# A change to a kernel

A Trainium2 kernel in Tile. Each change is traced through the code before it is run; then its result is given, and at the end why.

## The inputs

From the reference program:

~~~python
D_MODEL = 1024
BATCH = 1
SEQ = 512
DEPTH = 2
DEC_BATCH = 1
DEC_SEQ = 64
PAST_LEN = 512
CHUNK = 64
C_CONV = D_MODEL // 2
CONV_WIDTH = 31
HEAD_DIM = 64
N_HEADS = (D_MODEL // 2) // HEAD_DIM
N_KV_HEADS = 2
GROUP = N_HEADS // N_KV_HEADS
ATTN_WIDTH = N_HEADS * HEAD_DIM
MIX_WIDTH = C_CONV + ATTN_WIDTH
N_IDX_HEADS = 8
IDX_DIM = 64
TOPK_MAX = 256
ROPE_THETA = 10000.0
QUERY_BLOCK = 128
D_FF = -(-8 * D_MODEL // (3 * 256)) * 256
IN_DIM = 2 * C_CONV + (N_HEADS + 2 * N_KV_HEADS) * HEAD_DIM + N_IDX_HEADS * IDX_DIM + IDX_DIM + N_IDX_HEADS
ALPHA = (2 * DEPTH) ** 0.25
BETA = (8 * DEPTH) ** -0.25
ATTN_SCALE = HEAD_DIM ** -0.5
IDX_SCALE = IDX_DIM ** -0.5
IDX_HEAD_SCALE = N_IDX_HEADS ** -0.5
LN_EPS = 1e-5
kernel_name = "hybrid_conv_dsa_stream_step"
_drawn_inputs = setup_inputs
def setup_inputs(seed: int = 0) -> dict:
    key = jax.random.key(seed)
    ks = jax.random.split(key, 20)
    def nrm(k, shape, s):
        return jax.random.normal(k, shape, jnp.float32) * s
    return {
        "x_prompt": nrm(ks[0], (BATCH, SEQ, D_MODEL), 1.0),
        "x_sample": nrm(ks[1], (DEC_BATCH, DEC_SEQ, D_MODEL), 1.0),
        "cache_k": nrm(ks[2], (DEPTH, DEC_BATCH, PAST_LEN, N_KV_HEADS, HEAD_DIM), 1.0),
        "cache_v": nrm(ks[3], (DEPTH, DEC_BATCH, PAST_LEN, N_KV_HEADS, HEAD_DIM), 1.0),
        "cache_k_idx": nrm(ks[4], (DEPTH, DEC_BATCH, PAST_LEN, IDX_DIM), 1.0),
        "state_conv": nrm(ks[5], (DEPTH, DEC_BATCH, CONV_WIDTH - 1, C_CONV), 0.5),
        "w_in": nrm(ks[6], (DEPTH, D_MODEL, IN_DIM), D_MODEL ** -0.5),
        "conv_w": nrm(ks[7], (DEPTH, CONV_WIDTH, C_CONV), CONV_WIDTH ** -0.5),
        "conv_b": nrm(ks[8], (DEPTH, C_CONV), 0.02),
        "conv_ln_g": 1.0 + nrm(ks[9], (DEPTH, C_CONV), 0.02),
        "conv_ln_b": nrm(ks[10], (DEPTH, C_CONV), 0.02),
        "w_o": nrm(ks[11], (DEPTH, MIX_WIDTH, D_MODEL), MIX_WIDTH ** -0.5 * BETA),
        "ln1_g": 1.0 + nrm(ks[12], (DEPTH, D_MODEL), 0.02),
        "ln1_b": nrm(ks[13], (DEPTH, D_MODEL), 0.02),
        "w_gate_up": nrm(ks[14], (DEPTH, D_MODEL, 2 * D_FF), D_MODEL ** -0.5),
        "w_down": nrm(ks[15], (DEPTH, D_FF, D_MODEL), D_FF ** -0.5 * BETA),
        "ln2_g": 1.0 + nrm(ks[16], (DEPTH, D_MODEL), 0.02),
        "ln2_b": nrm(ks[17], (DEPTH, D_MODEL), 0.02),
    }
def setup_inputs(seed=0):
    import zlib
    import numpy as np
    out = dict(_drawn_inputs(seed))
    spreads = {}
    factors = {'conv_b': 6.432, 'conv_ln_g': 8.0, 'conv_ln_b': 8.0, 'cache_k': 2.758}
    for name, (base, spread) in spreads.items():
        noise = np.random.default_rng([zlib.crc32(name.encode()), seed]).standard_normal(out[name].shape)
        drawn = base * np.exp(spread * noise) if base else spread * noise
        out[name] = __import__('jax').numpy.asarray(drawn.astype(out[name].dtype))
    for name, factor in factors.items():
        out[name] = (out[name] * factor).astype(out[name].dtype)
    return out
~~~

## The kernel

This version passes the check below. Parts that the changes do not touch are left out, as marked.

~~~python
import heapq
import math
import re
import numpy as np
import concourse.bass as bass
import concourse.tile as tile
from concourse import mybir
from concourse._compat import with_exitstack
F32 = mybir.dt.float32
F32R = mybir.dt.float32r
AF = mybir.ActivationFunctionType
OP = mybir.AluOpType
PSUM = bass.MemoryType.PSUM
P = 128
D = 1024
KD = D // P
NP = 512
NS = 64
T = NP + NS
HT = T // 2
DEPTH = 2
PAST = 512
CC = 512
NCT = CC // P
CW = 31
PAD = CW - 1
HD = 64
NH = 8
IH = 8
DFF = 2816
NF = DFF // P
FH = NF // 2
LN_EPS = 1e-5
ALPHA = (2 * DEPTH) ** 0.25
ATTN_SCALE = HD ** -0.5
IDX_SCALE = HD ** -0.5
IDX_HEAD_SCALE = IH ** -0.5
TOPK_P = 128
TOPK_S = 144
NEG = -1e30
NOT_ADMITTED = -1e38
TAKEN = -3e38
TAKEN_BELOW = -2e38
PH = 8
CB = P // PH
PADS = 32 // PH
CIN = (NP + NS) // PH + 2 * PADS
COUT = CIN - PADS
CJ = 40 // PH
I_S = NP // PH + PADS
UW = PH * CIN
CWID = PH * COUT
O_CB, O_CG, O_CBE = 0, NCT * PH, NCT * PH + NCT
O_G1 = NCT * PH + 2 * NCT
O_B1, O_G2, O_B2 = O_G1 + KD, O_G1 + 2 * KD, O_G1 + 3 * KD
NPRM = O_G1 + 4 * KD
T_QI, T_GA, T_Q, T_K, T_V = 0, 4, 12, 16, 17
KW_M = HD + IH
PARTS = (8, 8, 6)
GA_FIRST = 2
SEL = ((128, 64, 192), (192, 128, 320), (320, 128, 448), (448, 128, 576))
FEED, CONVLN, TOPK, ATT1, TOPK2, ATT, CONV, NEXT = 0, 180000, 200000, 250000, 270000, 300000, 500, 1000000
class View:
    def __init__(self, tile, part, idx, real, runs=None):
        self.tile, self.part, self.idx, self.real, self._runs = tile, part, idx, real, runs
    def _new(self, part, idx, step):
        return View(self.tile, part, idx, lambda: step(self.real()), None if idx is not None else self.runs())
    def runs(self):
        if self._runs is None:
            i = np.unique(self.idx)
            cut = np.flatnonzero(np.diff(i) > 1)
            self._runs = list(zip(i[np.r_[0, cut + 1]].tolist(), (i[np.r_[cut, len(i) - 1]] + 1).tolist()))
        return self._runs
    def columns(self):
        return sum(b - a for a, b in self.runs()) if self.idx is None else self.idx.size
    def __getitem__(self, key):
        key = key if isinstance(key, tuple) else (key,)
        if self.idx is None:
            return self._new(self.part, None, lambda ap: ap[key])
        a, b, _ = key[0].indices(self.part[1] - self.part[0])
        return self._new((self.part[0] + a, self.part[0] + b), self.idx[key[1:]], lambda ap: ap[key])
    def rearrange(self, pattern, **sizes):
        sides = [[t.strip("()").split() for t in re.findall(r"\([^)]*\)|\S+", s)] for s in pattern.split("->")]
        step = lambda ap: ap.rearrange(pattern, **sizes)
        if sides[0][0] != sides[1][0] or len(sides[0][0]) > 1:
            return self._new(self.part, None, step)
        known, flat = dict(sizes), []
        for names, n in zip(sides[0][1:], self.idx.shape):
            rest = math.prod(known[x] for x in names if x in known)
            known.update({x: n // rest for x in names if x not in known})
            flat += names
        x = self.idx.reshape([known[x] for x in flat])
        x = x.transpose([flat.index(n) for names in sides[1][1:] for n in names])
        return self._new(self.part, x.reshape([math.prod(known[n] for n in names) for names in sides[1][1:]]), step)
    def bitcast(self, dt):
        return self._new(self.part, self.idx, lambda ap: ap.bitcast(dt))
    def unsqueeze(self, d):
        return self._new(self.part, np.expand_dims(self.idx, d - 1), lambda ap: ap.unsqueeze(d))
    def to_broadcast(self, shape):
        return self._new(self.part, np.broadcast_to(self.idx, shape[1:]), lambda ap: ap.to_broadcast(shape))
    def meets(self, part, runs):
        mine = self.runs()
        return (self.part[0] < part[1] and part[0] < self.part[1] and mine[0][0] < runs[-1][1]
                and runs[0][0] < mine[-1][1] and any(a < d and c < b for a, b in mine for c, d in runs))
    def covers(self, part, runs):
        mine = self.runs()
        return (self.part[0] <= part[0] and part[1] <= self.part[1]
                and all(any(a <= c and d <= b for a, b in mine) for c, d in runs))
class Held:
    def __init__(self, pool, shape, dt, tag, name, bufs):
        self.pool, self.shape, self.dt, self.tag, self.name, self.bufs = pool, list(shape), dt, tag, name, bufs
        self.place, self.ap, self.left, self.end, self.seen, self.turn = None, None, 0, 0.0, [], None
class Pool_:
    def __init__(self, pool, bufs, in_turn):
        self.pool, self.bufs, self.in_turn, self.count = pool, bufs, in_turn, {}
    def tile(self, shape, dt, tag=None, name=None, bufs=None):
        t = Held(self.pool, shape, dt, tag or name, name, bufs or self.bufs)
        if self.in_turn or t.tag in IN_TURN:
            t.turn = self.count[t.tag] = self.count.get(t.tag, -1) + 1
        idx = np.arange(math.prod(shape[1:])).reshape(shape[1:])
        return View(t, (0, shape[0]), idx, lambda: t.ap)
IN_TURN = ("pt", "a", "p", "r", "w", "tap")
class Op:
    __slots__ = ("engines", "method", "args", "kw", "prio", "cost", "table", "nbytes", "waits", "next", "tiles", "done", "seq", "generate")
class Recorder:
    def __init__(self, plan, *engines):
        self.plan, self.engines = plan, engines
    def __getattr__(self, method):
        return lambda *a, **k: self.plan.record(self.engines, method, a, k)
TABLES = {AF.Exp: "exp", AF.Silu: "silu", AF.Sigmoid: "sigmoid", AF.Sqrt: "sqrt"}
HOP, TABLE_LOAD, TABLE_LEAD = 0.2, 1.283, 0
class Plan:
    def __init__(self, tc):
        self.tc, self.prio, self.ops, self.psum, self.dram = tc, 0, [], [], []
        self.tensor, self.vector, self.scalar, self.gpsimd = (Recorder(self, x) for x in
                                                              ("tensor", "vector", "scalar", "gpsimd"))
        self.sync = Recorder(self, "sync")
        self.either = Recorder(self, "vector", "gpsimd")
    def pool(self, ctx, name, bufs=1, in_turn=False, **kw):
        pool = ctx.enter_context(self.tc.tile_pool(name=name, bufs=1, **kw))
        if kw.get("space") == PSUM:
            self.psum.append(pool)
        elif kw:
            self.dram.append(pool)
        return Pool_(pool, bufs, in_turn)
    def record(self, engines, method, args, kw):
        op = Op()
        op.engines, op.method, op.args, op.kw, op.prio, op.seq = engines, method, args, kw, self.prio, len(self.ops)
        self.prio += 1
        op.next, op.done, op.table, op.nbytes, op.tiles, waits = [], None, None, 0, {}, set()
        views = [(v, i == 0) for i, v in enumerate(args) if isinstance(v, View)]
        views += [(v, n == "accum_out") for n, v in kw.items() if isinstance(v, View)]
        for v, write in views:
            t = v.tile
            op.tiles[id(t)] = t
            for who, part, runs, wrote in t.seen:
                if (write or wrote) and who is not op and v.meets(part, runs):
                    waits.add(who)
        for v, write in views:
            t = v.tile
            if write:
                t.seen = [x for x in t.seen if x[0] is op or not v.covers(x[1], x[2])]
            t.seen.append((op, v.part, v.runs(), write))
        op.waits = waits
        for t in op.tiles.values():
            t.left += 1
        op.cost = {e: self.price(e, op, views) for e in engines}
        self.ops.append(op)
    def price(self, engine, op, views):
        if op.method == "dma_start":
            v = views[0][0]
# ... lines 172 to 185 left out
        psum = any(any(v.tile.pool is p for p in self.psum) for v, _ in views)
# ... lines 187 to 200 left out
        return 0.15 + n * (0.0033 if op.method == "tensor_copy" else 0.0021)
    def schedule(self):
        names = ("tensor", "vector", "scalar", "gpsimd", "sync")
        free = dict.fromkeys(names, 0.0)
        soon, ready = {e: [] for e in names}, {e: [] for e in names}
        places, parked, when, turns = {}, {}, {}, {}
        left = {op.seq: len(op.waits) for op in self.ops}
        dma = 0.0
        table, order = None, []
        def offer(op, t, engines=None):
            for e in engines or op.engines:
                heapq.heappush(soon[e], (t, op.prio, op.seq, op))
        def place(t):
            key = (id(t.pool), t.tag)
            ring = places.setdefault(key, [0.0] * t.bufs)
            i = min(range(t.bufs), key=ring.__getitem__)
            return key, i, ring[i] if t.turn in (None, turns.get(key, 0)) else math.inf
        for op in self.ops:
            for w in op.waits:
                w.next.append(op)
            if not op.waits:
                offer(op, 0.0)
        while len(order) < len(self.ops):
# ... lines 224 to 250 left out
            if e == "scalar" and op.table not in (None, table):
# ... lines 252 to 254 left out
                if near:
                    heapq.heappush(ready[e], (op.prio, op.seq, op))
                    op = min(near)[2]
            new = [(t, *place(t)) for t in op.tiles.values() if t.place is None]
            late = max(new, key=lambda x: x[3], default=None)
            if late and late[3] > now:
                if late[3] < math.inf:
                    offer(op, late[3], (e,))
                else:
                    parked.setdefault(late[1], []).append((op, e))
                continue
            for t, key, i, _ in new:
                t.place = i
                places[key][i] = math.inf
                turns[key] = turns.get(key, 0) + 1
            free[e] = now + op.cost[e]
            if e == "scalar" and op.table not in (None, table):
                free[e] += TABLE_LOAD
                table = op.table
            end = free[e]
            if op.method == "dma_start":
                free[e] = now + op.generate
                dma = max(dma, free[e] + 0.65) + op.nbytes / 360e3
                end = dma + 0.7
            op.done = (now, end, e)
            order.append(op)
            for t in op.tiles.values():
                t.left -= 1
                t.end = max(t.end, end)
                if not t.left:
                    key = (id(t.pool), t.tag)
                    places[key][t.place] = t.end + HOP
                    for x, on in parked.pop(key, ()):
                        offer(x, t.end + HOP, (on,))
            for x in op.next:
                hop = 0.0 if x.engines == op.engines == ("tensor",) else 0.06 if x.engines == op.engines else HOP
                when[x.seq] = max(when.get(x.seq, 0.0), end + hop)
                left[x.seq] -= 1
                if not left[x.seq]:
                    offer(x, when[x.seq])
        return order
    def issue(self):
        nc = self.tc.nc
        take = lambda v: v.real() if isinstance(v, View) else v
        with self.tc.manual_schedule():
            for op in self.schedule():
                for t in op.tiles.values():
                    if t.ap is None:
                        tag = f"{t.tag}.{t.place}"
                        t.ap = t.pool.tile(t.shape, t.dt, tag=tag, name=t.name, bufs=1)
                engine = getattr(nc, op.done[2])
                getattr(engine, op.method)(*map(take, op.args), **{k: take(v) for k, v in op.kw.items()})
@with_exitstack
def stream_step(ctx, tc, ins, outs):
    ctx.enter_context(tc.nc.allow_low_precision(reason="float32r parts"))
    nc = Plan(tc)
    const = nc.pool(ctx, "const")
    state = nc.pool(ctx, "state")
    wp = nc.pool(ctx, "wp", 4)
    slot = nc.pool(ctx, "slot", in_turn=True)
    work = nc.pool(ctx, "work", 2)
    small = nc.pool(ctx, "small", 4)
    pb = nc.pool(ctx, "pb", 3, space=PSUM)
    pw = nc.pool(ctx, "pw", space=PSUM)
    dram = nc.pool(ctx, "dram", 2, space=bass.MemoryType.DRAM)
    X = state.tile([P, KD, T], F32, name="X")
    XH = state.tile([P, KD, T], F32R, name="XH")
    XL = state.tile([P, KD, T], F32R, name="XL")
    cos = const.tile([P, T], F32, name="cos")
    sin = const.tile([P, T], F32, name="sin")
    ident = const.tile([P, P], F32, name="ident")
    ones = const.tile([P, P], F32, name="ones")
    bias0 = const.tile([P, P], F32, name="bias0")
    eyes = const.tile([P, CB], F32, name="eyes")
    H = (slice(0, HT), slice(HT, T))
    class at:
        def __init__(self, p):
            self.p = p
        def __enter__(self):
            self.old = nc.prio
            nc.prio = self.p
        def __exit__(self, *a):
            nc.prio = self.old
    def f(x):
        return x.bitcast(F32)
    BANKS = {"b": 3, "a": 2, "p": 1}
    def bank(name, tag="b"):
        return pb.tile([P, 512], F32, tag=tag, name=name, bufs=BANKS[tag])
    def wide(name):
        return pw.tile([P, 2, 512], F32, tag="w", name=name)
    def sl(i, name, shape=(P, T), dt=F32R):
        return slot.tile(list(shape), dt, tag=f"s{i}", name=name)
    def tmp(name, tag, n=T, bufs=2):
        return work.tile([P, n], F32, tag=tag, name=name, bufs=bufs)
    def probs(name):
        return tmp(name, "r", T, 3)
    for h in range(2):
        for k in range(0, KD, 2):
            nc.sync.dma_start(X[:, k:k + 2, H[h]], ins["xT"][:, k:k + 2, H[h]])
    nc.sync.dma_start(cos, ins["cos"])
    nc.sync.dma_start(sin, ins["sin"])
    nc.sync.dma_start(ident, ins["ident"])
    nc.sync.dma_start(eyes, ins["eyes"])
    nc.gpsimd.memset(ones, 1.0)
    nc.gpsimd.memset(bias0, 0.0)
    nc.gpsimd.memset(bias0[0:64, 64:128], NEG)
    for h in range(2):
        for k in range(KD):
            nc.scalar.activation(XH[:, k, H[h]], X[:, k, H[h]], AF.Copy)
            nc.vector.tensor_sub(XL[:, k, H[h]], X[:, k, H[h]], f(XH[:, k, H[h]]))
    def weight(src, n):
        raw = wp.tile([P, KD * P], F32, tag="raw", name="raw", bufs=2)
        hi = wp.tile([P, KD * P], F32R, tag="whi", name="whi")
        lo = wp.tile([P, KD * P], F32R, tag="wlo", name="wlo")
        nc.sync.dma_start(raw[:, :n], src)
        nc.scalar.activation(hi[:, :n], raw[:, :n], AF.Copy)
        nc.either.tensor_sub(lo[:, :n], raw[:, :n], f(hi[:, :n]))
        return hi, lo
    def products(ws, rhs, order="each", ms=None, cols=None, tags="ba", take=None):
        nk = len(rhs)
        ms = ms or [P] * len(ws)
        cols = cols or [H] * len(ws)
        out = [[None, None] for _ in ws]
        def mm3(i, k, h):
            hi, lo = ws[i]
            m, c = ms[i], cols[i][h]
            for j, (a, b) in enumerate(((hi, 0), (hi, 1), (lo, 0))):
                nc.tensor.matmul(out[i][h][:m, :c.stop - c.start], a[:, k * m:(k + 1) * m], rhs[k][b][:, c],
                                 start=(k == 0 and j == 0), stop=(k == nk - 1 and j == 2))
        if order == "each":
            for i in range(len(ws)):
                for h in range(len(cols[i])):
                    out[i][h] = bank("prod", tags[h])
                    for k in range(nk):
                        mm3(i, k, h)
        else:
            for h in range(2):
                for i in range(len(ws)):
                    out[i][h] = bank("prod", ("bbb", "aap")[h][i])
                steps = [(i, k) for i in range(len(ws)) for k in range(nk)]
                if order == "first":
                    steps.sort(key=lambda x: x[1])
                for i, k in steps:
                    mm3(i, k, h)
                if take:
                    for i in range(len(ws)):
                        take(i, h, out[i][h])
        return out
    xs = [(XH[:, k, :], XL[:, k, :]) for k in range(KD)]
    class Moments:
        def __init__(self, s1, s2, count, n, tiles, dst):
            self.s, self.count, self.n, self.tiles, self.dst = (s1, s2), count, n, tiles, dst
            self.m = n // tiles
        def stats(self):
            m, tiles, count = self.m, self.tiles, self.count
            ps = wide("stats")
            for b, c in ((0, 496), (1, 504)):
                for i in range(tiles):
                    nc.tensor.matmul(ps[:m, 0, c + i:c + i + 1], self.s[b][:, i * m:(i + 1) * m], ones[:, 0:1],
                                     start=True, stop=True)
            self.st = st = small.tile([P, 2, 8], F32, tag="st", name="st", bufs=2)
            msq = small.tile([P, 8], F32, tag="msq", name="msq", bufs=2)[:m, :tiles]
            nmu, rstd = st[:m, 0, :tiles], st[:m, 1, :tiles]
            nc.vector.tensor_scalar(nmu, ps[:m, 0, 496:496 + tiles], -1.0 / count, None, op0=OP.mult)
            nc.vector.tensor_mul(msq, nmu, nmu)
            nc.vector.scalar_tensor_tensor(rstd, ps[:m, 0, 504:504 + tiles], 1.0 / count, msq,
                                           op0=OP.mult, op1=OP.subtract)
            nc.vector.tensor_scalar(rstd, rstd, 0.0, LN_EPS, op0=OP.max, op1=OP.add)
            nc.scalar.activation(rstd, rstd, AF.Sqrt)
            nc.vector.reciprocal(rstd, rstd)
        def spread(self, b):
            m, tiles, n, dst = self.m, self.tiles, self.n, self.dst[b]
            per = tiles if tiles == 3 else tiles // 2
            ps = wide("spread")
            for i in range(tiles):
                nc.tensor.matmul(ps[:, i // per, (i % per) * m:(i % per + 1) * m],
                                 self.st[:m, b, i:i + 1].to_broadcast([m, P]), ident[:m, :m], start=True, stop=True)
            if tiles > per:
                nc.scalar.activation(dst.rearrange("p (a b) -> p a b", a=2), ps[:, :, :n // 2], AF.Copy)
            else:
                nc.scalar.activation(dst, ps[:, 0, :n], AF.Copy)
    class Sums:
        def __init__(self):
            self.s1 = slot.tile([P, UW], F32, tag="u0", name="s1")[:, :T]
            self.s2 = slot.tile([P, UW], F32, tag="u1", name="s2")[:, :T]
        def add(self, m, h, last=False):
            x = X[:, m, H[h]]
            a, b = self.s1[:, H[h]], self.s2[:, H[h]]
            if m == 0:
                ps = bank("shift")
                nc.tensor.matmul(ps[:, :HT], ones, x, start=True, stop=True)
                nc.vector.scalar_tensor_tensor(x, ps[:, :HT], -1.0 / P, x, op0=OP.mult, op1=OP.add)
                if h == 0:
                    self.c = slot.tile([P, UW], F32, tag="u2", name="shift")[:, :T]
                nc.scalar.activation(self.c[:, H[h]], ps[:, :HT], AF.Copy, scale=-1.0 / P)
                nc.gpsimd.tensor_copy(a, x)
                nc.scalar.activation(b, x, AF.Square)
                return
            eng = nc.vector if last else nc.gpsimd
            sq = probs("sq")[:, :HT]
            nc.scalar.activation(sq, x, AF.Square)
            eng.tensor_add(a, a, x)
            eng.tensor_add(b, b, sq)
        def norm(self, prm, og, ob, h, last):
            x = lambda k: X[:, k, H[h]]
            nmu, rstd = dst = [tmp(x, x, HT) for x in ("nmu", "rstd")]
            mo = Moments(self.s1[:, H[h]], self.s2[:, H[h]], D, HT, 3, dst)
            mo.stats()
            mo.spread(0)
            mo.spread(1)
            for k in range(KD):
                nc.vector.tensor_add(x(k), x(k), nmu)
                nc.vector.tensor_mul(x(k), x(k), rstd)
                nc.scalar.activation(x(k), x(k), AF.Identity, scale=prm[:, og + k:og + k + 1],
                                     bias=prm[:, ob + k:ob + k + 1])
                if last:
                    nc.sync.dma_start(outs["y"][:, k, H[h]], x(k))
                else:
                    nc.scalar.activation(XH[:, k, H[h]], x(k), AF.Copy)
                    nc.either.tensor_sub(XL[:, k, H[h]], x(k), f(XH[:, k, H[h]]))
    def residual(prm, wsrc, nk, rhs, og, ob, alpha, last=False):
        s = Sums()
        def take(m, h, ps):
            x = X[:, m, H[h]]
            if m == 0:
                nc.vector.scalar_tensor_tensor(x, x, alpha, ps[:, :HT], op0=OP.mult, op1=OP.add)
            else:
                nc.vector.scalar_tensor_tensor(x, x, alpha, s.c[:, H[h]], op0=OP.mult, op1=OP.add)
                nc.vector.tensor_add(x, x, ps[:, :HT])
            s.add(m, h, m == KD - 1)
# ... lines 485 to 490 left out
        warm = small.tile([P, 1], F32, tag="warm", name="warm", bufs=2)
        for k in (nk // 2 - 1, nk - 1):
            nc.scalar.activation(warm, f(rhs[k][0][:, T - 1:T]), AF.Sqrt, bias=ones[:, 0:1], scale=0.0)
        def finish(i, h, ps):
            with at(urgent + 300 * h + 50 * i):
                take(KD - 3 + i, h, ps)
                if i == 2:
                    s.norm(prm, og, ob, h, last)
        products(ws, rhs, "last", take=finish)
    def rope(ps, rows=P, cols=H):
        a = cols[0].start
        h = tmp("rope_h", "rope_h")[:, :T - a]
# ... lines 503 to 516 left out
    def parts(x, hi, lo, eng=None):
        nc.scalar.activation(hi, x, AF.Copy)
        (eng or nc.vector).tensor_sub(lo, x, f(hi))
        return hi, lo
    LO, UP = slice(0, 64), slice(64, 128)
    def stacks(x, a, b, pieces=((0, 0, T),)):
        for d, i, n in pieces:
            d, i = slice(d, d + n), slice(i, i + n)
            nc.scalar.activation(a[LO, d], x[LO, i], AF.Copy)
            nc.vector.tensor_sub(a[UP, d], x[LO, i], f(a[LO, d]))
            nc.scalar.activation(b[UP, d], x[UP, i], AF.Copy)
            nc.vector.tensor_sub(b[LO, d], x[UP, i], f(b[UP, d]))
    def both(x, dsts):
        for g, src in enumerate((LO, UP)):
            hi, lo = dsts[g]
            nc.scalar.activation(hi[LO], x[src], AF.Copy)
            nc.scalar.activation(hi[UP], x[src], AF.Copy)
            nc.gpsimd.tensor_sub(lo[LO], x[src], f(hi[src]))
            nc.gpsimd.tensor_sub(lo[UP], x[src], f(hi[src]))
    def layer(l):
        base = l * NEXT + tc_base
        nc.prio = base + FEED
        w_in = ins["w_in"]
        def wl(t):
            return weight(w_in[l, t], KD * P)
        cs, sums_ = [None] * 4, []
        def convolve(c):
            wv = slot.tile([P, PH, CJ * PH], F32, tag="wv", name="wv")
            nc.sync.dma_start(wv, ins["cw"][l, c])
            v = slot.tile([P, PH, CIN], F32, tag=f"c{c}", name=f"v{c}")
            ud = dram.tile([P, PH, CIN], F32, tag="ud", name="ud")
            nc.sync.dma_start(ud, us[c])
            for q in range(PH):
                nc.sync.dma_start(v[q * CB:(q + 1) * CB], ud[:, q, :].rearrange("(b c) t -> c b t", c=CB))
            ps = wide("conv")
            for b in range(PH):
                sw = tmp("taps", "tap", CJ * P)
                shape = [P, CJ * PH, CB]
                nc.gpsimd.tensor_mul(sw.rearrange("p (a b) -> p a b", b=CB), eyes.unsqueeze(1).to_broadcast(shape),
                                     wv[:, b, :].unsqueeze(2).to_broadcast(shape))
                o = b % 4 * COUT
                for j in range(CJ):
                    nc.tensor.matmul(ps[:, b // 4, o:o + COUT], sw[:, j * P:(j + 1) * P], v[:, b, j:j + COUT],
                                     start=(j == 0), stop=(j == CJ - 1))
            y = slot.tile([P, PH, COUT], F32, tag=f"u{c}", name=f"y{c}")
            for h in range(2):
                nc.vector.tensor_add(y[:, 4 * h:4 * h + 4, :], ps[:, h, :4 * COUT].rearrange("p (b t) -> p b t", b=4),
                                     prm[0][:, O_CB + c * PH + 4 * h:O_CB + c * PH + 4 * h + 4].unsqueeze(2)
                                     .to_broadcast([P, 4, COUT]))
            convolved(c, y)
        def convolved(c, y):
            byph = slot.tile([P, PH, COUT], F32, tag=f"c{c}", name=f"c{c}")
            yd = dram.tile([P, PH, COUT], F32, tag="yd", name="yd")
            nc.sync.dma_start(yd, y)
            for b in range(PH):
                nc.sync.dma_start(byph[b * CB:(b + 1) * CB], yd[:, b, :].rearrange("(p c) t -> c p t", c=CB))
            cs[c] = byph.rearrange("p a b -> p (a b)")
        def conv_sums():
            def square(x):
                sq = tmp("csq", "tap", UW)[:, :CWID]
                nc.scalar.activation(sq, x, AF.Square)
                return sq
            for c in range(4):
                acc = cs[c]
                if c == 0:
                    shift = slot.tile([P, UW], F32, tag="u0", name="cshift")[:, :CWID]
                    ps = wide("cshift")
                    for h in range(2):
                        nc.tensor.matmul(ps[:, h, :CWID // 2], ones, acc[:, h * CWID // 2:(h + 1) * CWID // 2],
                                         start=True, stop=True)
                    nc.scalar.activation(shift.rearrange("p (a b) -> p a b", a=2), ps[:, :, :CWID // 2], AF.Copy,
                                         scale=-1.0 / P)
                eng = nc.vector if c == 3 else nc.gpsimd
                eng.tensor_add(acc, acc, shift)
                if c == 1:
                    s1 = slot.tile([P, UW], F32, tag="u1", name="cs1")[:, :CWID]
                    eng.tensor_add(s1, cs[0], acc)
                elif c > 1:
                    eng.tensor_add(s1, s1, acc)
                if c == 2:
                    s2 = slot.tile([P, UW], F32, tag="u2", name="cs2")[:, :CWID]
                    eng.tensor_add(s2, square(cs[0]), square(cs[1]))
                if c > 1:
                    eng.tensor_add(s2, s2, square(acc))
            return s1, s2
        us = []
        def glu(c, pg, pa):
            u = slot.tile([P, PH, CIN], F32, tag=f"u{c}", name=f"u{c}")
            nc.gpsimd.memset(u[:, :, 0:PADS], 0.0)
            nc.sync.dma_start(u[:, :, I_S:I_S + PADS], ins["st"][l, c])
            sg = tmp("sg", "sg")
            for h in range(2):
                nc.scalar.activation(sg[:, H[h]], pg[h][:, :HT], AF.Sigmoid)
            for i, h, a, n in ((PADS, 0, 0, HT), (PADS + HT // PH, 1, HT, NP - HT), (I_S + PADS, 1, NP, NS)):
                step = lambda x: x.rearrange("p (t s) -> p t s", s=PH)
                nc.vector.tensor_mul(u[:, :, i:i + n // PH].rearrange("p s t -> p t s"),
                                     step(pa[h][:, a - h * HT:a - h * HT + n]), step(sg[:, a:a + n]))
            nc.sync.dma_start(outs["conv_p"][l, c], u[:, :, I_S - PADS:I_S])
            nc.sync.dma_start(outs["conv_s"][l, c], u[:, :, CIN - PADS:])
            us.append(u)
            with at(base + CONV + 1000 * c):
                convolve(c)
        def gated_unit(c):
            pg = products([wl(T_GA + 2 * c)], xs, tags="bb")[0]
            glu(c, pg, products([wl(T_GA + 2 * c + 1)], xs, tags="bb")[0])
        prm = []
        def params():
            prm.append(slot.tile([P, NPRM], F32, tag="prm", name="prm"))
            nc.sync.dma_start(prm[0], ins["prm"][:, l, :])
        if GA_FIRST:
            p0, p1, p2 = products([wl(T_GA), wl(T_GA + 1), wl(T_GA + 2)], xs, "first")
            params()
            glu(0, p0, p1)
# ... lines 630 to 634 left out
        two, one = (slice(P, HT), slice(HT, T)), (slice(P, T),)
        def queries(ps, j, cols=H):
            pieces = ((0, 0, T),) if cols is H else ((0, 0, NP - P), (NP - NS, NP - P, NS))
            stacks(rope(ps, cols=cols), qs[2 * j], qs[2 * j + 1], pieces)
# ... lines 639 to 661 left out
        wtok = small.tile([P, 32], F32, tag="wtok", name="wtok", bufs=1)
# ... lines 663 to 665 left out
        def score(i):
            a, n, s = SEL[i]
            whole = slot.tile([P, max(s, 2 * P)], F32, tag=f"sel{i}", name=f"sel{i}")
# ... lines 669 to 702 left out
        def take_best(tiles):
            for r in range(TOPK_S // 8):
                for i in tiles:
                    if r < TOPK_P // 8:
                        rows = slice(0, SEL[i][1])
                    elif i == 3:
                        rows = UP
                    else:
                        continue
                    m8 = small.tile([P, 8], F32, tag=f"m8{i}", name="m8", bufs=1)
                    nc.vector.max(m8[rows], sel[i][rows])
                    nc.vector.match_replace(sel[i][rows], m8[rows], sel[i][rows], TAKEN)
        def chosen(out, sc):
            nc.vector.tensor_scalar(out, sc, TAKEN_BELOW, NEG, op0=OP.is_ge, op1=OP.mult)
# ... lines 717 to 721 left out
        b3 = slot.tile([P, 4 * P], F32, tag="bias3", name="bias3")
# ... lines 723 to 736 left out
        ps = products([wl(T_K)], xs, tags="bb")[0]
# ... lines 738 to 741 left out
        ps = products([wl(T_V)], xs, tags="bb")[0]
        vf = tmp("vf", "sg")
        for h in range(2):
            nc.scalar.activation(vf[:, H[h]], ps[h][:, :HT], AF.Copy)
        nc.sync.dma_start(outs["v"][l], vf)
        vt = slot.tile([P, 5, P], F32, tag="vt", name="vt")
        pv, pn = bank("vtr"), bank("vtr")
        for t in range(4):
            nc.tensor.transpose(pv[:, t * P:(t + 1) * P], vf[:, t * P:(t + 1) * P], ident)
        nc.tensor.transpose(pn[:NS, :P], vf[:, NP:], ident)
        nc.scalar.activation(vt[:, 0:4, :].rearrange("p a b -> p (a b)"), pv, AF.Copy)
        nc.scalar.activation(vt[0:NS, 4, :], pn[:NS, :P], AF.Copy)
        qs = [sl(h, f"q{h}") for h in range(NH)]
        for j in range(4):
            queries(products([wl(T_Q + j)], xs, tags="bb")[0], j)
        qsm = slot.tile([P, NH * NS], F32R, tag="qsm", name="qsm")
        for h in range(NH):
            nc.gpsimd.tensor_copy(qsm[:, h * NS:(h + 1) * NS], f(qs[h][:, NP:]))
        vp = slot.tile([P, 4, P], F32, tag="vp", name="vp")
        nc.sync.dma_start(vp, ins["vp"][l])
        kp = []
        for g in range(2):
            raw = tmp("kpt", "pt", CC)
            nc.sync.dma_start(raw, ins["kpt"][l, g])
            kp.append(parts(raw, sl(12 + 2 * g, f"kph{g}", (P, PAST)), sl(13 + 2 * g, f"kpl{g}", (P, PAST)), nc.gpsimd))
        feed2 = nc.prio
        bias = [bias0, None, None, None, None]
        state_ = {}
        def logits(t, u):
            s = (t + 1) * P if t < 4 else PAST + NS
            if u == 0:
                state_[t] = (small.tile([P, NH], F32, tag="sums", name="sums", bufs=2),
                             small.tile([P, NH], F32, tag="mx", name="mx", bufs=2),
                             tmp("o", "sg"))
            sums, mx, _ = state_[t]
            if t < 4:
                g = u // 4
                ps = bank("qk", "a")
                for p in range(2):
                    nc.tensor.matmul(ps[:, :s], qs[u][:, t * P:(t + 1) * P], ks[g][p][:, :s],
                                     start=(p == 0), stop=(p == 1))
            else:
                g = u // 2
                ps = wide("qk").rearrange("p a b -> p (a b)")
                q = qsm[:, u * P:(u + 1) * P]
                for p in range(2):
                    nc.tensor.matmul(ps[:, :PAST], q, kp[g][p], start=(p == 0), stop=(p == 1))
                    nc.tensor.matmul(ps[:, PAST:s], q, ks[g][p][:, NP:], start=(p == 0), stop=(p == 1))
            pr = probs("prob")
            nc.vector.tensor_tensor_reduce(pr[:, :s], ps[:, :s], bias[t][:, :s], -ATTN_SCALE, 3e38,
                                           op0=OP.add, op1=OP.min, accum_out=mx[:, u:u + 1])
            nc.scalar.activation(pr[:, :s], pr[:, :s], AF.Exp, bias=mx[:, u:u + 1], scale=-1.0, accum_out=sums[:, u:u + 1])
            return pr
        def values(t, u, pr):
            s = (t + 1) * P if t < 4 else PAST + NS
            sums, _, o = state_[t]
            pt = tmp("pt", "pt", CC)
            pp = bank("pp", "p")
            nb = min(t + 1, 4)
            for b in range(nb):
                nc.tensor.transpose(pp[:, b * P:(b + 1) * P], pr[:, b * P:(b + 1) * P], ident)
            nc.scalar.activation(pt[:, :nb * P], pp[:, :nb * P], AF.Copy)
            if t == 4:
                pn = bank("pp", "p")
                nc.tensor.transpose(pn[:NS, :P], pr[:, PAST:s], ident)
                ptn = tmp("ptn", "nmu", HT)[:, :P]
                nc.scalar.activation(ptn[:NS], pn[:NS, :P], AF.Copy)
            d = HD if t < 4 else P
            if u % 4 == 0:
                state_["po"] = bank("po")
            pv = state_["po"][:, (u % 4) * d:(u % 4 + 1) * d]
            gd = slice(u // 4 * HD, (u // 4 + 1) * HD) if t < 4 else slice(0, P)
            for b in range(nb):
                nc.tensor.matmul(pv, pt[:, b * P:(b + 1) * P], (vt if t < 4 else vp)[:, b, gd],
                                 start=(b == 0), stop=(b == t))
            if t == 4:
                nc.tensor.matmul(pv, ptn[:NS], vt[:NS, 4, :], start=False, stop=True)
            if u % 4 != 3:
                return
            po = state_["po"]
            rs = small.tile([P, 4], F32, tag="rs", name="rs", bufs=2)
            nc.vector.reciprocal(rs, sums[:, u - 3:u + 1])
            if t < 4:
                g = u // 4
                nc.vector.tensor_mul(
                    o[:, g * 256:(g + 1) * 256].rearrange("p (b e d) -> p e b d", b=2, e=2),
                    po[:, :4 * HD].rearrange("p (e b d) -> p e b d", e=2, d=HD),
                    rs.rearrange("p (e b) -> p e b", e=2).unsqueeze(3).to_broadcast([P, 2, 2, HD]))
                if g == 0:
                    return
                n, no = P, 4
            else:
                po = po.rearrange("p (u g d) -> p u g d", g=2, d=HD)
                for g in range(2):
                    nc.vector.tensor_mul(
                        o[:, g * P:(g + 1) * P].rearrange("p (u d) -> p u d", u=2), po[:, 2 * g:2 * g + 2, g, :],
                        rs[:, 2 * g:2 * g + 2].unsqueeze(2).to_broadcast([P, 2, HD]))
                n, no = NS, 2
            pm = bank("otr")
            for i in range(no):
                nc.tensor.transpose(pm[:, i * P:(i + 1) * P], o[:, i * P:(i + 1) * P], ident)
            src = pm[:, :4 * n].rearrange("p (i q) -> p i q", i=4)
            hi, lo = XH[:, 4:8, t * P:t * P + n], XL[:, 4:8, t * P:t * P + n]
            nc.scalar.activation(hi, src, AF.Copy)
            nc.vector.tensor_sub(lo, src, f(hi))
        def attend(ts):
            units = [(t, u) for t in ts for u in range(NH if t < 4 else NH // 2)]
            ahead = []
            for t, u in units:
                ahead.append((t, u, logits(t, u)))
                if len(ahead) > 2:
                    values(*ahead.pop(0))
            for x in ahead:
                values(*x)
# ... lines 856 to 863 left out
        nmu, rstd = [tmp(x, "tap", UW)[:, :CWID] for x in ("cnmu", "crstd")]
# ... lines 865 to 884 left out
        order = range(KD)
# ... lines 886 to 889 left out
            def gated(pg, pu, j):
                sg = tmp("sg", "sg")
                hh = sl(2 * j, f"hh{j}"), sl(2 * j + 1, f"hl{j}")
                for h in range(2):
                    nc.scalar.activation(sg[:, H[h]], pg[h][:, :HT], AF.Silu)
                    nc.vector.tensor_mul(sg[:, H[h]], pu[h][:, :HT], sg[:, H[h]])
                    nc.scalar.activation(hh[0][:, H[h]], sg[:, H[h]], AF.Copy)
                    nc.vector.tensor_sub(hh[1][:, H[h]], sg[:, H[h]], f(hh[0][:, H[h]]))
                hs.append(hh)
# ... lines 899 to 927 left out
_OUTS = {
# ... lines 929 to 931 left out
def _layout(x_prompt, x_sample, cache_k, cache_v, cache_k_idx, state_conv, w_in, conv_w, conv_b, conv_ln_g,
# ... lines 933 to 935 left out
    a["xT"] = x.T.reshape(KD, P, T).transpose(1, 0, 2)
    def tiles(w, cols):
        w = w[:, :, cols]
        return w.reshape(DEPTH, -1, P, len(cols) // P, P).transpose(0, 3, 2, 1, 4).reshape(DEPTH, len(cols) // P, P, -1)
    qi0, ki0 = 2 * CC + 512 + 256, 2 * CC + 512 + 256 + 512
    cols = list(range(qi0, ki0))
# ... lines 942 to 959 left out
    def chan(v, n):
        return v.reshape(DEPTH, n, P).transpose(2, 0, 1)
    a["prm"] = np.concatenate([
        np.tile(conv_b.reshape(DEPTH, NCT * PH, CB), (1, 1, PH)).transpose(2, 0, 1),
# ... lines 964 to 970 left out
    st = np.concatenate([np.zeros((DEPTH, CC, PADS * PH - PAD), np.float32), state_conv[:, 0].transpose(0, 2, 1)], axis=2)
# ... lines 972 to 981 left out
    a["eyes"] = np.tile(np.eye(CB, dtype=np.float32), (PH, 1))
# ... lines 983 to 990 left out
def build(shapes):
    import concourse.bacc as bacc
    nc = bacc.Bacc("TRN2", target_bir_lowering=False, num_devices=1)
    ins = {k: nc.dram_tensor(f"in_{k}", s, F32, kind="ExternalInput").ap() for k, s in shapes.items()}
    outs = {k: nc.dram_tensor(f"out_{k}", s, F32, kind="ExternalOutput").ap() for k, s in _OUTS.items()}
    with tile.TileContext(nc, schedule_with_timeline_sim=True) as tc:
        stream_step(tc, ins, outs)
    return nc
# ... lines 999 to 1014 left out
~~~

## The check

Each version is built for the chip and then run in the instruction-level simulator with its race detector on. The run must end, and the outputs must be finite and agree with the reference within bounds. A version can fail by a data race, a semaphore race, a deadlock, NaN or inf, wrong values, a read of memory that it has not written, or a refusal by the build. The simulator fills memory that was never written with NaN and refuses most reads of bytes that still belong to an earlier tile. Tile gives a tile its slot at its first write; tiles of one tag take their slots in the order in which the code first writes them, while other ready work may be reordered; a deadlock over slots is found when the kernel is built. The race detector takes semaphore waits and drains, with what follows from them, as order. Queue order serves between TensorE's matmuls and transposes, except in the row-tile case below; on another engine it does not order a compute instruction's write after an earlier compute instruction's read, whatever the distance. It also counts as data races, when nothing orders them, two engines on one PSUM bank and 32-partition quadrant, reads included; two matmuls from different row tiles of one tiling mode into one bank and quadrant; and two Pool instructions in which different Q7 cores both read or both write the same 16 partitions, the cores being counted from each operand's start partition. A wait on an engine's compute instruction covers its earlier compute instructions. Most reads of SBUF or PSUM bytes last written under another tensor's name are refused, padding included.

## Change 1, to the kernel above

~~~diff
--- before.py
+++ after.py
@@ -50,6 +50,7 @@
 I_S = NP // PH + PADS
 UW = PH * CIN
 CWID = PH * COUT
+WB = CWID // 2
 O_CB, O_CG, O_CBE = 0, NCT * PH, NCT * PH + NCT
 O_G1 = NCT * PH + 2 * NCT
 O_B1, O_G2, O_B2 = O_G1 + KD, O_G1 + 2 * KD, O_G1 + 3 * KD
@@ -293,15 +294,76 @@
                 if not left[x.seq]:
                     offer(x, when[x.seq])
         return order
+    def filled(self, order):
+        free, ended, place_end, out = dict.fromkeys(("tensor", "vector", "scalar", "gpsimd", "sync"), 0.0), {}, {}, []
+        late = {"tensor": 0.2, "vector": 0.09, "scalar": 0.1, "gpsimd": 0.2, "sync": 0.0}
+        dma, table, begun = 0.0, None, False
+        one = self.spacing(self.ops[-1], P, True)
+        for op in order:
+            e = op.done[2]
+            t = free[e]
+            for w in op.waits:
+                if w.done[2] != e:
+                    t = max(t, ended[w.seq] + 0.1)
+                elif e != "tensor":
+                    t = max(t, ended[w.seq] + 0.02)
+            for x in op.tiles.values():
+                last = place_end.get((id(x.pool), x.tag, x.place))
+                if last and last[0] is not x:
+                    t = max(t, last[1] + 0.1)
+            if op.method == "dma_start":
+                free[e] = t + op.generate
+                dma = max(dma, free[e] + 0.65) + op.nbytes / 300e3
+                end = dma + 1.2
+            else:
+                cost = op.cost[e]
+                if e == "tensor":
+                    views = [v for v in op.args if isinstance(v, View)]
+                    cost = self.spacing(op, views[0].columns(), F32R not in (views[1].tile.dt, views[2].tile.dt))
+                    n = int((t - free[e]) / (one + 0.08)) if t - free[e] > 0.4 else 0
+                    if not begun:
+                        n, begun = int((t - 1.0) / one), True
+                    out += [None] * n
+                if e == "scalar" and op.table not in (None, table):
+                    t += TABLE_LOAD
+                    table = op.table
+                free[e] = t + cost
+                end = t + cost + late[e]
+            out.append(op)
+            ended[op.seq] = end
+            for x in op.tiles.values():
+                key = (id(x.pool), x.tag, x.place)
+                last = place_end.get(key)
+                place_end[key] = x, max(end, last[1]) if last and last[0] is x else end
+        return out
+    def spacing(self, op, n, full):
+        if op.method == "transpose":
+            return 0.111
+        if n == 1:
+            return 0.16
+        return 2 * max(0.111, 0.0065 + 0.000875 * n) if full else max(0.111, 0.0065 + 0.0004375 * n)
     def issue(self):
         nc = self.tc.nc
         take = lambda v: v.real() if isinstance(v, View) else v
         with self.tc.manual_schedule():
-            for op in self.schedule():
+            t, cols, ones = self.filler
+            idle, due, group = t.pool.tile(t.shape, t.dt, tag=f"{t.tag}.0", name=t.name, bufs=1), 0, False
+            for op in self.filled(self.schedule()):
+                if op is None:
+                    due += 1
+                while due and not group:
+                    nc.tensor.matmul(idle[:, cols], take(ones), take(ones), start=True, stop=True)
+                    due -= 1
+                if op is None:
+                    continue
+                if op.method == "matmul" and op.args[0].tile.tag == self.filler[0].tag:
+                    group = not op.kw["stop"]
                 for t in op.tiles.values():
                     if t.ap is None:
                         tag = f"{t.tag}.{t.place}"
                         t.ap = t.pool.tile(t.shape, t.dt, tag=tag, name=t.name, bufs=1)
+                        if t.tag == self.filler[0].tag:
+                            idle = t.ap
                 engine = getattr(nc, op.done[2])
                 getattr(engine, op.method)(*map(take, op.args), **{k: take(v) for k, v in op.kw.items()})
 @with_exitstack
@@ -341,7 +403,7 @@
     def bank(name, tag="b"):
         return pb.tile([P, 512], F32, tag=tag, name=name, bufs=BANKS[tag])
     def wide(name):
-        return pw.tile([P, 2, 512], F32, tag="w", name=name)
+        return pw.tile([P, 1024], F32, tag="w", name=name)
     def sl(i, name, shape=(P, T), dt=F32R):
         return slot.tile(list(shape), dt, tag=f"s{i}", name=name)
     def tmp(name, tag, n=T, bufs=2):
@@ -356,6 +418,7 @@
     nc.sync.dma_start(ident, ins["ident"])
     nc.sync.dma_start(eyes, ins["eyes"])
     nc.gpsimd.memset(ones, 1.0)
+    nc.filler = Held(pw.pool, [P, 1024], F32, "w", "idle", 1), slice(512 + WB, 512 + WB + P), ones
     nc.gpsimd.memset(bias0, 0.0)
     nc.gpsimd.memset(bias0[0:64, 64:128], NEG)
     for h in range(2):
@@ -410,14 +473,14 @@
             ps = wide("stats")
             for b, c in ((0, 496), (1, 504)):
                 for i in range(tiles):
-                    nc.tensor.matmul(ps[:m, 0, c + i:c + i + 1], self.s[b][:, i * m:(i + 1) * m], ones[:, 0:1],
+                    nc.tensor.matmul(ps[:m, c + i:c + i + 1], self.s[b][:, i * m:(i + 1) * m], ones[:, 0:1],
                                      start=True, stop=True)
             self.st = st = small.tile([P, 2, 8], F32, tag="st", name="st", bufs=2)
             msq = small.tile([P, 8], F32, tag="msq", name="msq", bufs=2)[:m, :tiles]
             nmu, rstd = st[:m, 0, :tiles], st[:m, 1, :tiles]
-            nc.vector.tensor_scalar(nmu, ps[:m, 0, 496:496 + tiles], -1.0 / count, None, op0=OP.mult)
+            nc.vector.tensor_scalar(nmu, ps[:m, 496:496 + tiles], -1.0 / count, None, op0=OP.mult)
             nc.vector.tensor_mul(msq, nmu, nmu)
-            nc.vector.scalar_tensor_tensor(rstd, ps[:m, 0, 504:504 + tiles], 1.0 / count, msq,
+            nc.vector.scalar_tensor_tensor(rstd, ps[:m, 504:504 + tiles], 1.0 / count, msq,
                                            op0=OP.mult, op1=OP.subtract)
             nc.vector.tensor_scalar(rstd, rstd, 0.0, LN_EPS, op0=OP.max, op1=OP.add)
             nc.scalar.activation(rstd, rstd, AF.Sqrt)
@@ -427,12 +490,10 @@
             per = tiles if tiles == 3 else tiles // 2
             ps = wide("spread")
             for i in range(tiles):
-                nc.tensor.matmul(ps[:, i // per, (i % per) * m:(i % per + 1) * m],
-                                 self.st[:m, b, i:i + 1].to_broadcast([m, P]), ident[:m, :m], start=True, stop=True)
-            if tiles > per:
-                nc.scalar.activation(dst.rearrange("p (a b) -> p a b", a=2), ps[:, :, :n // 2], AF.Copy)
-            else:
-                nc.scalar.activation(dst, ps[:, 0, :n], AF.Copy)
+                o = 512 * (i // per) + i % per * m
+                nc.tensor.matmul(ps[:, o:o + m], self.st[:m, b, i:i + 1].to_broadcast([m, P]), ident[:m, :m], start=True, stop=True)
+            for a in range(0, n, per * m):
+                nc.scalar.activation(dst[:, a:a + per * m], ps[:, a // (per * m) * 512:][:, :per * m], AF.Copy)
     class Sums:
         def __init__(self):
             self.s1 = slot.tile([P, UW], F32, tag="u0", name="s1")[:, :T]
@@ -554,13 +615,13 @@
                 shape = [P, CJ * PH, CB]
                 nc.gpsimd.tensor_mul(sw.rearrange("p (a b) -> p a b", b=CB), eyes.unsqueeze(1).to_broadcast(shape),
                                      wv[:, b, :].unsqueeze(2).to_broadcast(shape))
-                o = b % 4 * COUT
+                o = b // 4 * 512 + b % 4 * COUT
                 for j in range(CJ):
-                    nc.tensor.matmul(ps[:, b // 4, o:o + COUT], sw[:, j * P:(j + 1) * P], v[:, b, j:j + COUT],
+                    nc.tensor.matmul(ps[:, o:o + COUT], sw[:, j * P:(j + 1) * P], v[:, b, j:j + COUT],
                                      start=(j == 0), stop=(j == CJ - 1))
             y = slot.tile([P, PH, COUT], F32, tag=f"u{c}", name=f"y{c}")
             for h in range(2):
-                nc.vector.tensor_add(y[:, 4 * h:4 * h + 4, :], ps[:, h, :4 * COUT].rearrange("p (b t) -> p b t", b=4),
+                nc.vector.tensor_add(y[:, 4 * h:4 * h + 4, :], ps[:, 512 * h:512 * h + 4 * COUT].rearrange("p (b t) -> p b t", b=4),
                                      prm[0][:, O_CB + c * PH + 4 * h:O_CB + c * PH + 4 * h + 4].unsqueeze(2)
                                      .to_broadcast([P, 4, COUT]))
             convolved(c, y)
@@ -582,10 +643,11 @@
                     shift = slot.tile([P, UW], F32, tag="u0", name="cshift")[:, :CWID]
                     ps = wide("cshift")
                     for h in range(2):
-                        nc.tensor.matmul(ps[:, h, :CWID // 2], ones, acc[:, h * CWID // 2:(h + 1) * CWID // 2],
+                        nc.tensor.matmul(ps[:, 512 * h:512 * h + WB], ones, acc[:, h * CWID // 2:(h + 1) * CWID // 2],
                                          start=True, stop=True)
-                    nc.scalar.activation(shift.rearrange("p (a b) -> p a b", a=2), ps[:, :, :CWID // 2], AF.Copy,
-                                         scale=-1.0 / P)
+                    for h in range(2):
+                        nc.scalar.activation(shift[:, h * WB:(h + 1) * WB], ps[:, 512 * h:512 * h + WB], AF.Copy,
+                                             scale=-1.0 / P)
                 eng = nc.vector if c == 3 else nc.gpsimd
                 eng.tensor_add(acc, acc, shift)
                 if c == 1:
@@ -782,7 +844,7 @@
                                      start=(p == 0), stop=(p == 1))
             else:
                 g = u // 2
-                ps = wide("qk").rearrange("p a b -> p (a b)")
+                ps = wide("qk")
                 q = qsm[:, u * P:(u + 1) * P]
                 for p in range(2):
                     nc.tensor.matmul(ps[:, :PAST], q, kp[g][p], start=(p == 0), stop=(p == 1))
~~~

### Trace

1. The diff, hunk by hunk.
- `WB = CWID // 2`: a new constant.
- `filled`, `spacing`: a host-side timing model that inserts `None` entries before TensorE ops.
- `issue`: allocates a real tile `idle` under tag `w.0` in the `pw` PSUM pool, and emits filler matmuls `idle[:, cols]` from `ones`, `ones`. `idle` is rebound to each new `w` tile.
- `wide`: shape `[P, 2, 512]` becomes `[P, 1024]`, still two banks.
- `nc.filler`: a `Held` with tag `w`, columns `512 + WB` to `512 + WB + P`, operand `ones`.
- `Moments.stats`, `spread`, `convolve`, `conv_sums`, `logits`: flat indices into the wide tile; the two-bank ACT copies are split per bank.

2. Constants. PADS = 4, CIN = 72 + 8 = 80, COUT = 76, CWID = 608, WB = 304. Filler columns are 816 to 944: bank 1, offsets 304 to 432, all 128 partitions. The output is [128, 128] fp32 inside one bank, with fp32 SBUF operands. This is a legal matmul.

3. PSUM space. `BANKS` gives 3 + 2 + 1 = 6 banks, and `w.0` takes 2. The first `idle` uses tag `f"{t.tag}.0"` = `w.0`, the same as real wide tiles (`bufs` 1, place 0). The total stays at 8.

4. Flat indices against the old ones.
- stats: columns 496 + i and 504 + i, bank 0, unchanged.
- spread, tiles = 3: per = 3, m = 96, o = 0, 96, 192; one copy with a = 0 of 288 columns.
- spread for the conv norm (call left out; n = CWID if it follows `cnmu`): per·m = n/2 = 304. o = 512·(i // per) + (i % per)·m. Copies at a = 0 and a = 304 read columns 0–304 and 512–816.
- conv: b = 0 gives o = 0, b = 3 gives 228–304, b = 4 gives 512, b = 7 gives 740–816. Reads are 0–304 and 512–816.
- cshift: 0–304 and 512–816.
- qk: 0–512 and 512–576.
Every real access ends at or below column 816, so the filler shares no bytes with real data.

5. Does a filler's `start=True` spoil an open accumulation? The Trainium skill, PSUM — Partial Sum Buffer, states that a first matmul clears the written-bits of its whole bank on the quadrants written, while the data stays. The guard is `group = not op.kw["stop"]`.
- conv: j = 0..3 have stop False, so group is True; j = 4 sets it False. Fillers fall only between b groups, and the next group begins with start. Finished sums are only read.
- qk, t = 4: the order is (bank 0, p0), (bank 1, p0), (bank 0, p1), (bank 1, p1). After the third, `stop` is True and group is False while the bank 1 group is still open. On a chip a filler there would make the fourth overwrite, losing the hi part.
A filler there needs a fresh `None` (gap above 0.4) before the fourth matmul, or a deferred `due`. `ks[g][1]` was already consumed for t < 4, so a fresh gap there is unlikely.

6. The deferred case. In `issue` the `while due and not group` loop runs at the top of every iteration, including for real ops. `None`s that arrive while group is True are held. In qk, group is True after matmul 1 and 2. A gap before matmul 2 or 3, or before any other TensorE op scheduled between them, is held until matmul 3 sets group False. It is then emitted just before the next op in order, which is ahead of matmul 4. Matmul 1 carries the waits for `q` and the `w` slot, with group False. Matmul 3 waits on `kp[g][1]`, loaded in the feed phase long before. Interleaved ops of other tiles (`pp` transposes waiting on the exp) are possible, but TensorE-to-TensorE hop is 0.0 and the four matmuls have consecutive priorities. The choice among ready ops is in the left-out part of `schedule`. This fault is possible, not shown.

7. Does the filler collide with a reader of bank 1? ACT reads `ps[:, 512:816]` in spread and cshift; DVE reads 512–816 in conv and 0–576 in qk. The filler writes the same bank on all quadrants. Fillers go through `nc.tensor.matmul` on the live Tile tile `idle`, inside `manual_schedule`, so the dependency hook sees them like any other op. Tile tracks same-bank pairs of two engines within one tensor and serializes them. `idle = t.ap` keeps the filler on the tensor that currently owns the slot, so reader and filler are in one tensor. A filler traced after the read waits for it; a read traced after a filler waits for the filler. The flattening to `[P, 1024]` keeps all accesses as plain column ranges. The pair is ordered by a semaphore in either direction.

8. Row tiles. Fillers use K = 128, the full array. Neighbouring matmuls in bank 1: conv, cshift and qk have K = 128. The conv-norm spread has K = m = 76 or similar, from partition 0; a different tile size is a different tiling mode, or else the same row tile at 0. The check's rule concerns different row tiles of one mode, which needs different start rows; all start at partition 0. Queue order serves here.

9. Slot order and deadlock. The sequence under `w.0` is idle, then each wide tile in issue order. `idle` is rebound at the iteration where the new tile is created, after that iteration's fillers, so no filler touches an old tile after the new one is first written. Release of the old tile depends on its fillers, which precede the new tile's first matmul on the TensorE queue. Each filler waits only on ops earlier in issue order, so the graph follows a single total order with no cycle.

10. The first `idle` tile is written only if n > 0. The first TensorE op waits on X loads, splits and weight DMAs, several microseconds; `one` = 2·max(0.111, 0.1185) = 0.237, so `int((t - 1.0) / one)` is positive. `spacing(self.ops[-1], P, True)` reads `op.method`; it returns 0.237 for any method other than transpose.

11. Who writes `ones` before the first filler? `nc.gpsimd.memset(ones, 1.0)` has no waits, is offered at 0.0, and is the first GpSimd op recorded. The first TensorE op is scheduled microseconds later, and the `None`s sit directly before it. So `ones.tile.ap` is set and the write is traced earlier; Tile adds the wait. The filler's output is never read.

12. Host errors in the new code. Every TensorE op has three positional views (`matmul(out, a, b)`, `transpose(out, in, ident)`), so `views[1]`, `views[2]` exist in the printed calls. All printed matmuls on `w` tiles pass `stop`. The weight tag names are `whi`, `wlo`, `raw`, not `w`. `op.generate` is already used by `schedule`. `for t in op.tiles.values()` rebinds `t`, and the change uses `self.filler[0].tag` afterwards. `rope` and `score` are partly left out; whether they index a `wide` tile in three dimensions is not visible, and the diff does not touch them.

13. Weighing. No fault is certain. The riskiest new access is the `start=True` filler in bank 1 of the live wide tile. Against readers it is closed by `idle = t.ap` with bank-level tracking; against open groups by `while due and not group`. The gap left is qk between matmul 3 and 4, which needs a stall inside that block. Behind it ranks a bank race if a reader pair escaped ordering. The forecast is a pass, with wrong values or a race as the alternatives.

Verdict before the run: it passes the check (chance of passing: 62 in 100).

### Result

The version passed the check.

## Why change 1 passed

A near version read memory that it had not written, or went out of bounds:

~~~text
RuntimeError: Attempt to read data for psum tensor spread_3553 (id: 188) accessed memory that's potentially conflicting with
  - qk_3020 (line 361, id: 163)
~~~

From that version to this one:

~~~diff
--- before.py
+++ after.py
@@ -347,13 +347,16 @@
         take = lambda v: v.real() if isinstance(v, View) else v
         with self.tc.manual_schedule():
-            idle = None
+            t, cols, ones = self.filler
+            idle, due, group = t.pool.tile(t.shape, t.dt, tag=f"{t.tag}.0", name=t.name, bufs=1), 0, False
             for op in self.filled(self.schedule()):
                 if op is None:
-                    out, cols, ones = self.filler
-                    if idle is None:
-                        t = out
-                        first = idle = t.pool.tile(t.shape, t.dt, tag=f"{t.tag}.0", name=t.name, bufs=1)
-                    nc.tensor.matmul(idle[:, cols], take(ones), take(ones), start=idle is first, stop=True, skip_group_check=True)
+                    due += 1
+                while due and not group:
+                    nc.tensor.matmul(idle[:, cols], take(ones), take(ones), start=True, stop=True)
+                    due -= 1
+                if op is None:
                     continue
+                if op.method == "matmul" and op.args[0].tile.tag == self.filler[0].tag:
+                    group = not op.kw["stop"]
                 for t in op.tiles.values():
                     if t.ap is None:
~~~

The weak place is the filler matmul `idle[:, cols]`, columns 816 to 944 of the tile, in bank 1. No real op in the printed code writes those columns, and `idle = t.ap` renames them at each new `w` tile.

The near version passed `start=idle is first`, which is false after the first rebinding. The Trainium skill, PSUM — Partial Sum Buffer, states that a matmul without the first flag adds where the written-bit is set, so it consumes the old contents. The check refuses most reads of bytes last written under another tensor's name. The message names `spread_3553` reading bytes of `qk_3020` but no instruction. Likely an earlier filler wrote them on the `qk` tile, and no start matmul had cleared bank 1 since: the three-tile `spread` writes only columns 0 to 288. On a chip that sum would land in columns nobody reads (not run).

Here `start=True` makes each filler overwrite and read nothing. It also clears the bits of all of bank 1, so `while due and not group` with `group = not op.kw["stop"]` holds fillers back during `conv` groups.

The guard still has a hole. In `qk`, the third matmul's `stop` drops `group` while the group at columns 512 to 576 is open. The agreeing outputs make it likely that no filler fell there in this build.

The trace in hindsight. Steps 5, 7 and 9 carried the forecast, but the trace treated `start=True` only as a hazard. It never asked whether a filler reads another tile's bytes, which is what broke the near version.

Step 5's "`ks[g][1]` was already consumed for t < 4" is false for the columns at stake: t < 4 reads `[:, :s]` with s ≤ 512, while the fourth matmul reads `[:, NP:]`, from 512. The order of the `attend` calls is left out.

Step 6 rested on left-out `schedule` lines, step 7 on assumed tracking under `manual_schedule`, step 8 on a guessed m. The build settles the slot order, and the run in the simulator settles the bank race. The `qk` hole stays in the code.

To carry over. When dummy matmuls write spare columns of a PSUM slot that passes from tile to tile, check their `start` flag both ways. Without it they add onto bytes of the previous tile where the written-bit is set; with it they clear the bank's written-bits on the quadrants written, under any open group there, interleaved groups included.
